# A change to a kernel

A Trainium2 kernel in raw Bass. Each change is traced through the code before it is run; then its result is given, and at the end why.

## The inputs

From the reference program:

~~~python
D_MODEL = 1024
BATCH = 1
SEQ = 512
DEPTH = 2
HEAD_DIM = 64
NSA_HEADS = 8
NSA_KV_GROUPS = 2
NSA_HPG = NSA_HEADS // NSA_KV_GROUPS
CMP_LEN = 32
CMP_STRIDE = 16
CMP_HIDDEN = 256
SEL_BLOCK = 64
SEL_TOPK = 16
WINDOW = 512
NSA_QBLOCK = 64
FORCE_BONUS = 1e4
GLA_HEADS = 4
GLA_DK = 32
GLA_DV = 64
GLA_RANK = 16
GLA_TAU = 16.0
GLA_CHUNK = 64
SG_GROUPS = 4
SG_CH = 64
SG_CHUNK = 128
NSA_W = NSA_HEADS * HEAD_DIM
GLA_W = GLA_HEADS * GLA_DV
SG_W = SG_GROUPS * SG_CH
D_MIX = NSA_W + GLA_W + SG_W
KV_W = NSA_KV_GROUPS * HEAD_DIM
IN_SIZES = (NSA_W, KV_W, KV_W, KV_W, KV_W, KV_W, KV_W, NSA_HEADS * 3,
            GLA_HEADS * GLA_DK, GLA_HEADS * GLA_DK, GLA_W, GLA_RANK, GLA_W, 2 * SG_W)
D_IN = sum(IN_SIZES)
D_FF = -(-8 * D_MODEL // (3 * 256)) * 256
ROPE_THETA = 10000.0
NORM_EPS = 1e-6
DEPTH_2 = 1
GRID_W = 64
D_A = D_MODEL
A_BLOCKS = 16
A_BW = D_A // A_BLOCKS
CONV_W = 4
RG_C = 8.0
N_HEADS = 16
D_B = N_HEADS * HEAD_DIM
WIN_R = 8
WIN_C = 16
EPS = 1e-6
def setup_inputs(seed=0):
    out = dict(first_inputs(seed))
    for name, value in second_inputs(seed + 1).items():
        if name != "x":
            out[name + "_2"] = value
    return out
def setup_inputs(seed=0):
    import zlib
    import numpy as np
    out = dict(_drawn_inputs(seed))
    spreads = {}
    factors = {'attn_norm': 4.469,
     'cmp_pos_k': 8.0,
     'gla_b_up': 5.706,
     'gla_norm': 8.0,
     'sg_ln_g': 8.0,
     'sg_ln_b': 8.0,
     'ffn_norm': 4.712,
     'g_pre_2': 3.258,
     'b_r_f_2': 38.778,
     'b_i_f_2': 27.379,
     'b_r_b_2': 44.263,
     'b_i_b_2': 29.013,
     'rpb_2': 8.0,
     'g_final_2': 8.497,
     'cmp_pos_v': 4.108}
    for name, (base, spread) in spreads.items():
        noise = np.random.default_rng([zlib.crc32(name.encode()), seed]).standard_normal(out[name].shape)
        drawn = base * np.exp(spread * noise) if base else spread * noise
        out[name] = __import__('jax').numpy.asarray(drawn.astype(out[name].dtype))
    for name, factor in factors.items():
        out[name] = (out[name] * factor).astype(out[name].dtype)
    return out
~~~

## The kernel

This version passes the check below. Parts that the changes do not touch are left out, as marked.

~~~python
import concourse.bass as bass
from concourse import mybir
from contextlib import ExitStack
S, D, P = 512, 1024, 128
DEPTH = 2
KT = D // P
NT = S // P
HD = 64
HEADS, GROUPS, BR = 8, 2, 3
CMP_LEN, CMP_STRIDE = 32, 16
NC = (S - CMP_LEN) // CMP_STRIDE + 1
GH, GDK, GDV = 4, 32, 64
TAU = 16.0
# ... lines 14 to 77 left out
VEC, VEC_N = columns([
# ... lines 79 to 113 left out
def build(nc, a_x, a_w, a_cmp, a_mod, a_c, a_const, a_misc, a_vec, a_rgw, a_rpb, a_out):
# ... lines 115 to 123 left out
    with ctx:
# ... lines 125 to 129 left out
        def sb(name, shape, dt=F32):
            n = 4
            for k in shape[1:]:
                n *= k
            t = at(name, shape, dt, place[0])
            place[0] += (n + 31) // 32 * 32
            return t
# ... lines 137 to 146 left out
        vec = sb("vec", [P, VEC_N])
        rstd = sb("rstd", [P, S])
        tmp = sb("tmp", [P, S])
# ... lines 150 to 155 left out
        lam_n = sb("lam_n", [P, 2 * KT])
# ... lines 157 to 163 left out
        after = place[0]
# ... lines 165 to 194 left out
        y_hi, y_lo = a_hi, a_lo
        xc = sb("xc", [P, KT, S])
        merged = at("merged", [P, KT, S], F32, place[0])
        qkv = sb("qkv", [P, 2, 3, S])
        rg = sb("rg", [P, 6, S])
        zs = sb("zs", [P, 2, S])
        P2 = sb("P2", [P, 4, 256])
        PT2 = sb("PT2", [P, 4, 256])
        vW = sb("vW", [P, 8, P])
        asq = sb("asq", [P, S])
# ... lines 205 to 211 stand in the diff
        assert max(end1, end2) <= nc.sbuf_usable_end
        PS = ctx.enter_context(nc.psum_tensor("PS", [P, 8, S], F32))
        decay_sq = [asq[:, :], xpad[:, 0:S]]
        padded = [xpad[:, :], rg[:, 0:2, :].rearrange("p a b -> p (a b)")[:, 0:S + 3]]
# ... lines 216 to 227 left out
        def v_(name):
            return vec[:, VEC[name][0]:VEC[name][1]]
# ... lines 230 to 241 left out
        sums2 = [tmp[:, :], work[:, 4, :]]
# ... lines 243 to 248 left out
        uses = {}
        class Signal:
            def __init__(self, name):
                self.sem, self.n, self.seen = sem(name), 0, {}
            def raised(self):
                self.n += 1
                return self.n
            def seen_by(self, who, k=1):
                self.seen[who] = self.seen.get(who, 0) + k
                return self.seen[who]
# ... lines 259 to 266 left out
        rgw_in = sem("rgw_in")
# ... lines 268 to 274 left out
        dve_chain = Signal("dve_chain")
        act_chain = Signal("act_chain")
        h_hi = Signal("h_hi")
        h_lo = Signal("h_lo")
# ... lines 279 to 298 left out
        to_act = Signal("to_act")
        to_dve = Signal("to_dve")
# ... lines 301 to 316 left out
        gain_ok = Signal("gain_ok")
        shift_ok = Signal("shift_ok")
        pad_ok = Signal("pad_ok")
# ... lines 320 to 325 stand in the diff
        rstd_pool = Signal("rstd_pool")
        last_square = Signal("last_square")
        def filling(name):
            b, k = uses[name]
            return full[b], k + 1
        def emptying(name):
            b, k = uses[name]
            return free[b], k + 1
        def room(name):
            b, k = uses[name]
            return free[b], k
        def emptied(name):
            return free[uses[name][0]]
# ... lines 339 to 347 left out
        def _(pe):
            st = {"n": 0, "sub": 0}
            def claim(name, b):
                uses[name] = (b, fills[b])
                fills[b] += 1
                return fills[b] > 1
# ... lines 354 to 369 left out
            def gemm(name, b, hi, lo, n=KT, fresh=None, midway=None, within=None):
                if claim(name, b):
                    pe.wait_ge(*room(name))
                out = PS[:, b, :]
                for k in range(n):
                    if fresh is not None and k >= fresh:
                        pe.wait_ge(h_lo.sem, h_lo.seen_by("pe"))
# ... lines 377 to 382 left out
            def stats(key, which=0):
                b = (7, 6)[which]
                if claim(key, b):
                    pe.wait_ge(*room(key))
# ... lines 387 to 393 left out
            def one(name, lhsT, rhs, cols=S, rows=P):
                b = aux_bank()
                if claim(name, b):
                    pe.wait_ge(*room(name))
# ... lines 398 to 718 left out
            for m in range(EARLY):
# ... lines 720 to 722 left out
                for k in range(KT):
                    if m == 0:
# ... lines 725 to 727 left out
                        pe.wait_ge(h_lo.sem, h_lo.seen_by("pe"))
# ... lines 729 to 742 left out
            def turn_values(p):
                for hh in range(2):
                    if claim(("vT", p, hh), (7, 4)[hh]):
                        pe.wait_ge(*room(("vT", p, hh)))
                for n in range(8):
                    k0 = LOW[n // 2] * ROWS + n % 2 * P
                    for hh in range(2):
                        r = slice(HD * hh, HD * hh + HD)
                        ins = nc.tensor.transpose(PS[:, (7, 4)[hh], n * HD:(n + 1) * HD], qkv[r, p % 2, 2, k0:k0 + P],
                                                  ident[r, r])
                        if n == 7:
                            ins.then_inc(filling(("vT", p, hh))[0], 1)
            def near_scores(u):
                p, half = divmod(u, 2)
                for hh in range(2):
                    if claim(("S2", u, hh), 2 + hh):
                        pe.wait_ge(*room(("S2", u, hh)))
                for n in range(2):
                    i = 2 * half + n
                    for hh in range(2):
                        r = slice(HD * hh, HD * hh + HD)
                        ins = nc.tensor.matmul(PS[:, 2 + hh, n * 256:(n + 1) * 256],
                                               qkv[r, p % 2, 0, i * P:(i + 1) * P],
                                               qkv[r, p % 2, 1, LOW[i] * ROWS:(LOW[i] + KC) * ROWS],
# ... lines 767 to 769 left out
            def near_turn(u):
                pe.wait_ge(scaled.sem, scaled.seen_by("pe"))
                for r in range(2):
                    if claim(("PT2", u, r), 4 + r):
                        pe.wait_ge(*room(("PT2", u, r)))
                for n in range(8):
                    for r in range(2):
                        q = slice(HD * r, HD * r + HD)
# ... lines 778 to 781 left out
            def near_values(u):
                p, half = divmod(u, 2)
                if half == 0:
                    if claim(("O2", p), 6):
                        pe.wait_ge(*room(("O2", p)))
                if half == 0:
                    for hh in range(2):
                        pe.wait_ge(*emptying(("vT", p, hh)))
# ... lines 790 to 792 left out
                for n in range(2):
                    i = 2 * half + n
                    for c in range(2):
                        for hh in range(2):
                            p0 = HD * hh
                            ins = nc.tensor.matmul(PS[p0:p0 + HD, 6, i * P:(i + 1) * P], vW[:, 2 * i + c, p0:p0 + HD],
# ... lines 799 to 803 left out
                else:
                    ins.then_inc(filling(("O2", p))[0], 1)
            for t in range(KT + 1):
                p = t - 1
                for place_, part in enumerate(("q", "k", "v", "z", "za")):
                    second = 2 * p + 1 if p >= 0 and part == "v" else None
                    if t < KT:
                        gemm((part, t), gb % 2, b_hi, b_lo, within=second)
                        gb += 1
                    else:
                        gemm(("gate", place_), gate_bank(place_), b_hi, b_lo, within=second)
# ... lines 815 to 823 stand in the diff
                        near_values(2 * p)
                        near_turn(2 * p + 1)
                    elif p >= 0 and part == "za":
                        near_values(2 * p + 1)
# ... lines 828 to 842 stand in the diff
                    gemm(("gate", n + AHEAD), gate_bank(n + AHEAD), b_hi, b_lo)
            for m in range(KT):
                gemm(("wo", m), m % 4, b_hi, b_lo, fresh=0 if m == 0 else None)
            pe.wait_ge(sum_ok.sem, sum_ok.seen_by("pe"))
            if claim(("n3",), 7):
                pe.wait_ge(*room(("n3",)))
# ... lines 849 to 860 left out
        def by_row(ap):
            return ap.rearrange("p (r c) -> p r c", c=GRID)
        def by_column(ap):
            return ap.rearrange("p (c r) -> p r c", r=ROWS)
        BIAS_DMAS = 2 * QC
        def load_bias(eng, t, dmas):
            for n in dmas:
# ... lines 868 to 870 left out
                eng.dma_start(bias[c * ROWS:(c + 1) * ROWS, 2 * (t % 2) + hh, :, :], src)\
# ... lines 872 to 874 left out
        def _(act):
            A = nc.scalar.activation
            def load_ln():
                A(warm[:, :], epst[:, 0:1], ACT.Ln).then_inc(act_chain.sem, 1)
                act.wait_ge(act_chain.sem, act_chain.raised())
            def high_part(n):
# ... lines 881 to 883 left out
                A(w_hi[:, n % RING, :, :], raw[:, n % RING, :, :], ACT.Copy).then_inc(high_ok.sem, 1)
                act.wait_ge(high_ok.sem, high_ok.raised())
            def inverse_rms(key, n, dst=None, src=None):
# ... lines 887 to 889 left out
                A(d, PS[:, 7, :] if src is None else src, ACT.Ln, scale=1.0 / n, bias=epst[:, 0:1])\
                    .then_inc(emptied(key), 1)
                act.wait_ge(*emptying(key))
            def square(k):
                if k >= 2 and k != 3:
                    act.wait_ge(sq_used.sem, sq_used.seen_by("act"))
                A(sq[:, k % 2, :], x[:, k, :], ACT.Square).then_inc(squares.sem, 1)
# ... lines 897 to 899 left out
            act.dma_start(vec[:, :], a_vec).then_inc(vec_in, 16)
# ... lines 901 to 906 left out
            for l in range(DEPTH):
                gain = v_("g_attn")[:, l * KT:(l + 1) * KT]
                for k in range(KT):
# ... lines 910 to 913 left out
                    A(a_hi[:, k, :], x[:, k, :], ACT.Copy, scale=gain[:, k:k + 1]).then_inc(h_hi.sem, 1)
                    act.wait_ge(h_hi.sem, h_hi.raised())
                    if l:
                        square(k)
                if l == 0:
                    high_part(1)
                    for k in range(KT):
                        A(work[:, k, :], x[:, k, :], ACT.Square).then_inc(squares.sem, 1)
# ... lines 922 to 925 left out
                A(rstd[:, :], rstd[:, :], ACT.Exp, scale=-0.5).then_inc(rstd_ok.sem, 1)
                act.wait_ge(rstd_ok.sem, rstd_ok.raised())
                act.wait_ge(misc_in, 16 * (l + 1))
                if l == 0:
                    A(lam_z[:, :], v_("lam"), ACT.Abs).then_inc(act_chain.sem, 1)
# ... lines 931 to 933 left out
                def further(name):
                    t = T.get(name)
                    if name in ROTATED:
# ... lines 937 to 939 left out
                        for to in range(0, P, HD // 2):
                            src = to ^ HD // 2
                            scale = (1.0 if to & HD // 2 else -1.0) * (HD ** -0.5 if name[0] == "q" else 1.0)
# ... lines 943 to 1002 left out
                def factor_exps(j):
# ... lines 1004 to 1007 left out
                    A(factors[j][:, 3 * P:4 * P], decay[:, j * P:(j + 1) * P], ACT.Exp,
                      scale=-1.0 / TAU, bias=small[:, 4 + j:5 + j]).then_inc(fexp_ok.sem, 1)
# ... lines 1010 to 1084 left out
                def exps(u):
                    i, br = row_block(u), u % 2
                    w = (i + 1) * P
                    for hh in range(2):
                        act.wait_ge(max_ok.sem, max_ok.seen_by("act"))
                        A(work[:, 2 * br + hh, 0:w], PS[:, 2 * br + hh, 0:w], ACT.Exp, scale=-1.0,
                                       bias=nmax[:, br, hh:hh + 1], accum_out=sums[:, br, hh:hh + 1])\
# ... lines 1092 to 1098 left out
                def compressed_turned(j):
                    act.wait_ge(*filling((l, "PTc", j)))
                    A(PTc[:, j % 2, :], PS[0:64, 7, :], ACT.Copy).then_inc(emptied((l, "PTc", j)), 1)
# ... lines 1102 to 1106 left out
                for u in range(U):
# ... lines 1108 to 1117 left out
                    if u % 8 == 0 and u:
                        t = u // 8 - 1
                        act.wait_ge(*filling((l, "O", t)))
                        A(proj[:, t, :], PS[:, 6, :], ACT.Copy).then_inc(emptied((l, "O", t)), 1)
# ... lines 1122 to 1126 left out
                    if u in BESIDE:
                        name, step = BESIDE[u]
                        if step == "T":
                            act.wait_ge(*filling((l, name, step)))
                            A(proj[:, T[name], :], PS[:, 7, :], ACT.Copy)\
                                .then_inc(emptied((l, name, step)), 1)
                            act.wait_ge(*emptying((l, name, step)))
                    if u == 13:
                        act.wait_ge(to_act.sem, to_act.seen_by("act"))
                        A(small[:, 48:52], small[:, 33:40:2], ACT.Ln, bias=epst[:, 0:1]).then_inc(act_chain.sem, 1)
                        act.wait_ge(act_chain.sem, act_chain.raised())
                        A(small[:, 48:52], small[:, 48:52], ACT.Exp, scale=-0.5).then_inc(to_dve.sem, 1)
                        act.wait_ge(to_dve.sem, to_dve.raised())
# ... lines 1140 to 1146 left out
                    if CONVERT_FROM <= u < CONVERT_FROM + OUT_READY:
                        k = u - CONVERT_FROM
                        A(o_hi[k], mixed[k], ACT.Copy).then_inc(h_hi.sem, 1)
                        act.wait_ge(h_hi.sem, h_hi.raised())
                for k in range(OUT_READY, KT - 1):
                    act.wait_ge(gated_ok.sem, gated_ok.seen_by("act"))
                    A(o_hi[k], mixed[k], ACT.Copy).then_inc(h_hi.sem, 1)
                    act.wait_ge(h_hi.sem, h_hi.raised())
                act.wait_ge(*filling((l, "O", HEADS // 2 - 1)))
                A(o_hi[KT - 1], PS[:, 6, :], ACT.Copy).then_inc(h_hi.sem, 1)
                act.wait_ge(h_hi.sem, h_hi.raised())
                act.dma_start(csil, a_c).then_inc(c_in, 16)
                gain = m_("g_ffn")
                for k in range(KT):
                    act.wait_ge(*emptying((l, "out", k)))
                    A(a_hi[:, k, :], x[:, k, :], ACT.Copy, scale=gain[:, k:k + 1]).then_inc(h_hi.sem, 1)
                    act.wait_ge(h_hi.sem, h_hi.raised())
                    square(k)
                inverse_rms((l, "ss2"), D)
                A(rstd[:, :], rstd[:, :], ACT.Exp, scale=-0.5).then_inc(rstd_ok.sem, 1)
# ... lines 1167 to 1170 left out
                for c in range(FCH):
                    for f in range(FT):
                        act.wait_ge(to_act.sem, to_act.seen_by("act"))
# ... lines 1174 to 1181 left out
                            act.dma_start(mod_w, a_mod[m]).then_inc(mod_in, 16)
                        A(work[:, f % 2, :], work[:, f % 2, :], ACT.Silu).then_inc(to_dve.sem, 1)
                        act.wait_ge(to_dve.sem, to_dve.raised())
# ... lines 1185 to 1190 stand in the diff
                square(k)
                A(work[:, k % 2, :], x[:, k, :], ACT.Square, scale=v_("g_fin1")[:, k:k + 1]).then_inc(squares.sem, 1)
                act.wait_ge(squares.sem, squares.raised())
                A(a_hi[:, k, :], x[:, k, :], ACT.Copy, scale=gainm[:, k:k + 1]).then_inc(h_hi.sem, 1)
                act.wait_ge(h_hi.sem, h_hi.raised())
            load_ln()
            act.wait_ge(*emptying(("n2",)))
            A(tmp[:, :], tmp[:, :], ACT.Ln).then_inc(act_chain.sem, 1)
# ... lines 1199 to 1205 stand in the diff
                act.wait_ge(h_hi.sem, h_hi.raised())
                if k in (2, 6):
                    high_part(BY_ACT[(2, 6).index(k)])
            act.wait_ge(pad_ok.sem, pad_ok.seen_by("act"))
            for m in range(KT):
                row = padded[m % 2]
                if m < EARLY:
                    act.wait_ge(*emptying(("xa", m)))
                    A(row[:, 2:S + 2], row[:, 2:S + 2], A_ID, bias=shifted[:, m:m + 1]).then_inc(act_chain.sem, 1)
                    act.wait_ge(act_chain.sem, act_chain.raised())
                else:
                    act.wait_ge(conv_ok.sem, m - 1)
                    act.wait_ge(*filling(("xa", m)))
                    A(row[:, 2:S + 2], PS[:, m % 4, :], ACT.Copy).then_inc(emptied(("xa", m)), 1)
                    act.wait_ge(*emptying(("xa", m)))
                A(xc[:, m, :], row[:, 0:S], A_ID, scale=v_("conv_w")[:, m:m + 1], bias=v_("conv_b")[:, m:m + 1])\
# ... lines 1222 to 1226 left out
            A(rstd[:, :], rstd[:, :], ACT.Exp, scale=-0.5).then_inc(rstd_ok.sem, 1)
            act.wait_ge(rstd_ok.sem, rstd_ok.raised())
            def near_exps(u):
# ... lines 1230 to 1232 left out
                for i in range(4):
                    if i % 2 == 0:
                        act.wait_ge(max_ok.sem, max_ok.seen_by("act"))
                    ins = A(P2[:, i, :], PS[:, 2 + i // 2, i % 2 * 256:(i % 2 + 1) * 256], ACT.Exp, scale=-1.0,
                            bias=sm2[:, i:i + 1], accum_out=sm2[:, 4 + i:5 + i])
# ... lines 1238 to 1240 left out
                    else:
                        ins.then_inc(act_chain.sem, 1)
                        act.wait_ge(act_chain.sem, act_chain.raised())
            def near_turned(u):
                if u % 2:
                    act.wait_ge(pv_done.sem, PV_FIRST + u // 2 + 1)
                act.wait_ge(*filling(("PT2", u, 0)))
# ... lines 1248 to 1253 stand in the diff
                act.wait_ge(*filling(("gate", n)))
                A(gate_tile(n), PS[:, uses[("gate", n)][0], :], ACT.Sigmoid).then_inc(emptied(("gate", n)), 1)
                act.wait_ge(*emptying(("gate", n)))
# ... lines 1257 to 1275 stand in the diff
                        merging_gate(n)
                if p >= 0:
# ... lines 1278 to 1281 left out
                    for d in range(2):
                        act.wait_ge(to_act.sem, to_act.seen_by("act"))
                        A(rg[:, 4 + d, :], rg[:, 4 + d, :], ACT.Sqrt).then_inc(to_dve.sem, 1)
                        act.wait_ge(to_dve.sem, to_dve.raised())
                if t < KT:
                    if t >= 2:
                        act.wait_ge(*emptying(("O2", t - 2)))
                    act.wait_ge(*filling(("z", t)))
                    A(zs[:, t % 2, :], PS[:, uses[("z", t)][0], :], ACT.Silu)\
                        .then_inc(emptied(("z", t)), 1)
                    act.wait_ge(*emptying(("z", t)))
# ... lines 1293 to 1326 stand in the diff
                if n == KT + 2:
                    act.wait_ge(*filling(("prod", KT - 1)))
                    for k in range(KT):
                        A(y_hi[:, k, :], xc[:, k, :], ACT.Copy).then_inc(h_hi.sem, 1)
                        act.wait_ge(h_hi.sem, h_hi.raised())
            for m in range(KT):
                act.wait_ge(to_act.sem, to_act.seen_by("act"))
                A(b_hi[:, m, :], merged[:, m, :], ACT.Copy).then_inc(h_hi.sem, 1)
                act.wait_ge(h_hi.sem, h_hi.raised())
            for k in range(KT):
# ... lines 1337 to 1339 left out
                else:
                    act.wait_ge(sq_used.sem, sq_used.seen_by("act"))
                    A(sq[:, k % 2, :], x[:, k, :], ACT.Square).then_inc(last_square.sem, 1)
                    act.wait_ge(last_square.sem, last_square.raised())
                if k in POOL_ENDS:
                    A(xc[:, k, :], x[:, k, :], ACT.Copy, scale=v_("g_fin2")[:, k:k + 1]).then_inc(act_chain.sem, 1)
                    act.wait_ge(act_chain.sem, act_chain.raised())
            inverse_rms(("n3",), D)
            A(PS[:, 6, :], rstd[:, :], ACT.Exp, scale=-0.5).then_inc(rstd_ok.sem, 1)
            act.wait_ge(rstd_ok.sem, rstd_ok.raised())
            A(rstd[:, :], rstd[:, :], ACT.Exp, scale=-0.5).then_inc(rstd_pool.sem, 1)
            act.wait_ge(rstd_pool.sem, rstd_pool.raised())
        @block.vector
        def _(dve):
            V = nc.vector
            TT, TS, STT, CP = V.tensor_tensor, V.tensor_scalar, V.scalar_tensor_tensor, V.tensor_copy
            V.memset(proj[:, T["gate"], :], 0.0).then_inc(dve_chain.sem, 1)
# ... lines 1357 to 1359 left out
            V.memset(epst[:, :], EPS).then_inc(eps_ok.sem, 1)
            dve.wait_ge(eps_ok.sem, eps_ok.raised())
            V.memset(kblk[:, :, :], 0.0).then_inc(dve_chain.sem, 1)
            dve.wait_ge(dve_chain.sem, dve_chain.raised())
            V.memset(vblk[:, :, :], 0.0).then_inc(blocks_ok.sem, 1)
            dve.wait_ge(blocks_ok.sem, blocks_ok.raised())
            V.memset(Pc[:, :, :, :], 0.0).then_inc(dve_chain.sem, 1)
# ... lines 1367 to 1371 left out
            def add_squares(k, end=KT - 1):
                dve.wait_ge(squares.sem, squares.seen_by("dve"))
                if k:
                    ins = TT(sums2[0], sq[:, 0, :] if k == 1 else sums2[0], sq[:, k % 2, :], ALU.add)
# ... lines 1376 to 1381 left out
            def add_twin_squares(k):
                for which in range(2):
                    dve.wait_ge(squares.sem, squares.seen_by("dve"))
                    first, second = (sq[:, 0, :], sq[:, 1, :]) if which == 0 else (work[:, 0, :], work[:, 1, :])
                    if k:
                        ins = TT(sums2[which], first if k == 1 else sums2[which], second if k % 2 else first, ALU.add)
# ... lines 1388 to 1396 left out
            def low_normed(k, gain):
                dve.wait_ge(h_hi.sem, h_hi.seen_by("dve"))
                STT(a_lo[:, k, :], x[:, k, :], gain[:, k:k + 1], a_hi[:, k, :].bitcast(F32),
                    ALU.mult, ALU.subtract).then_inc(h_lo.sem, 1)
                dve.wait_ge(h_lo.sem, h_lo.raised())
            def modulation():
                TT(modv[:, :], modv[:, :], v_("b_c"), ALU.add).then_inc(dve_chain.sem, 1)
                dve.wait_ge(dve_chain.sem, dve_chain.raised())
                STT(gainm[:, :], modv[:, KT:2 * KT], 1.0, v_("g_pre"), ALU.add, ALU.mult).then_inc(dve_chain.sem, 1)
# ... lines 1406 to 1410 left out
                TT(shift[:, :, 1], modv[:, 0:KT], shift[:, :, 0].bitcast(F32), ALU.subtract).then_inc(dve_chain.sem, 1)
# ... lines 1412 to 1416 left out
            for l in range(DEPTH):
# ... lines 1418 to 1634 left out
                def scale(u):
# ... lines 1636 to 1826 left out
            TS(tmp[:, :], PS[:, 7, :], EPS / D, EPS * EPS, ALU.mult, ALU.add).then_inc(dve_chain.sem, 1)
            dve.wait_ge(dve_chain.sem, dve_chain.raised())
            dve.wait_ge(*filling(("n2",)))
            STT(tmp[:, :], PS[:, 6, :], 1.0 / D, tmp[:, :], ALU.mult, ALU.add).then_inc(emptied(("n2",)), 1)
            dve.wait_ge(*emptying(("n2",)))
            for row in padded:
                V.memset(row[:, 0:2], 0.0).then_inc(dve_chain.sem, 1)
# ... lines 1834 to 1840 left out
            dve.wait_ge(to_dve.sem, to_dve.seen_by("dve"))
            for k in range(KT + 1):
                if k < KT:
                    STT(xc[:, k, :], x[:, k, :], gainm[:, k:k + 1], tmp[:, :], ALU.mult, ALU.mult)\
                        .then_inc(to_act.sem, 1)
                    dve.wait_ge(to_act.sem, to_act.raised())
                if k:
                    j = k - 1
                    dve.wait_ge(h_hi.sem, h_hi.seen_by("dve"))
                    STT(b_lo[:, j, :], xc[:, j, :], modv[:, j:j + 1], b_hi[:, j, :].bitcast(F32),
                        ALU.add, ALU.subtract).then_inc(h_lo.sem, 1)
                    dve.wait_ge(h_lo.sem, h_lo.raised())
            dve.wait_ge(*filling(("shift",)))
            V.tensor_reduce(shifted[:, :], PS[:, 4, 0:2 * EARLY].rearrange("p (m c) -> p m c", c=2), AX.X, ALU.add)\
                .then_inc(emptied(("shift",)), 1)
            dve.wait_ge(*emptying(("shift",)))
            def scaled_early(m):
                dve.wait_ge(*filling(("xa", m)))
                TT(padded[m % 2][:, 2:S + 2], PS[:, m % 4, :], tmp[:, :], ALU.mult).then_inc(emptied(("xa", m)), 1)
# ... lines 1860 to 1862 left out
            for m in range(KT):
# ... lines 1864 to 1866 left out
                for j in range(1, 4):
                    ins = STT(xc[:, m, :], padded[m % 2][:, j:j + S], cw[:, j * KT + m:j * KT + m + 1], xc[:, m, :],
                              ALU.mult, ALU.add)
# ... lines 1870 to 1876 left out
            def near_maxima(u):
# ... lines 1878 to 1880 left out
                for n in range(2):
# ... lines 1882 to 1884 left out
                    TT(s, s, bias[:, 2 * (p % 2):2 * (p % 2) + 2, ::-1, off:off + KC], ALU.add).then_inc(dve_chain.sem, 1)
                    dve.wait_ge(dve_chain.sem, dve_chain.raised())
                for hh in range(2):
                    for n in range(2):
                        s = PS[:, 2 + hh, n * 256:(n + 1) * 256].rearrange("p (c r) -> p c r", r=ROWS)
                        mask = nm[:, 2 * half + n, :].unsqueeze(2).to_broadcast([P, KC, ROWS])
                        ins = V.tensor_tensor_reduce(s, s, mask, -1.0, -2 * NEG_MASK, ALU.add, ALU.min,
# ... lines 1892 to 1897 left out
            def near_scale(u):
                for hh in range(2):
                    dve.wait_ge(*emptying(("S2", u, hh)))
                V.reciprocal(sm2[:, 8:12], sm2[:, 4:8]).then_inc(dve_chain.sem, 1)
                dve.wait_ge(dve_chain.sem, dve_chain.raised())
                TT(P2[:, :, :], P2[:, :, :], sm2[:, 8:12].unsqueeze(2).to_broadcast([P, 4, 256]), ALU.mult)\
                    .then_inc(scaled.sem, 1)
                dve.wait_ge(scaled.sem, scaled.raised())
            def near_turned(u):
                if u % 2:
                    dve.wait_ge(pv_done.sem, PV_FIRST + u // 2 + 1)
                dve.wait_ge(*filling(("PT2", u, 1)))
# ... lines 1910 to 1915 stand in the diff
                dve.wait_ge(to_act.sem, to_act.raised())
            def recurrence(p, d):
                a, i_, e = rg[:, 2 * d, :], rg[:, 2 * d + 1, :], rg[:, 4 + d, :]
                TT(i_, i_, xc[:, p, :], ALU.mult).then_inc(dve_chain.sem, 1)
                dve.wait_ge(dve_chain.sem, dve_chain.raised())
                dve.wait_ge(to_dve.sem, to_dve.seen_by("dve"))
# ... lines 1922 to 1933 stand in the diff
                    dve.wait_ge(*filling(("q", t)))
# ... lines 1935 to 1940 stand in the diff
                        STT(x[:, k, :], x[:, k, :], v_("g_fin1")[:, k:k + 1], rstd[:, :], ALU.mult, ALU.mult)\
                            .then_inc(dve_chain.sem, 1)
                        dve.wait_ge(dve_chain.sem, dve_chain.raised())
# ... lines 1944 to 1954 stand in the diff
                        decay_factor(0)
                    near_turned(2 * p)
                    near_scale(2 * p + 1)
                    if t == KT:
                        near_turned(2 * p + 1)
                        dve.wait_ge(to_dve.sem, to_dve.seen_by("dve", 2))
# ... lines 1961 to 1966 left out
                    TT(tmp[:, :], rg[:, 4, :], rg[:, 5, :], ALU.add).then_inc(dve_chain.sem, 1)
                    dve.wait_ge(dve_chain.sem, dve_chain.raised())
                    TT(tmp[:, :], tmp[:, :], sq[:, p % 2, :], ALU.mult).then_inc(to_act.sem, 1)
                    dve.wait_ge(to_act.sem, to_act.raised())
                    dve.wait_ge(*filling(("O2", p)))
                    dve.wait_ge(*emptying(("z", p)))
# ... lines 1973 to 1982 stand in the diff
                    .then_inc(h_lo.sem, 1)
                dve.wait_ge(h_lo.sem, h_lo.raised())
            for n in range(2 * KT):
# ... lines 1986 to 1990 left out
                else:
                    m = n - KT
                    TT(tmp[:, :], PS[:, 2 + n % 2, :], gate_tile(n), ALU.mult).then_inc(emptied(("prod", n)), 1)
                    dve.wait_ge(*emptying(("prod", n)))
                    TT(merged[:, m, :], merged[:, m, :], tmp[:, :], ALU.add).then_inc(to_act.sem, 1)
                    dve.wait_ge(to_act.sem, to_act.raised())
                if n == KT - 1:
                    for t in range(KT):
                        dve.wait_ge(h_hi.sem, h_hi.seen_by("dve"))
                        TT(y_lo[:, t, :], xc[:, t, :], y_hi[:, t, :].bitcast(F32), ALU.subtract)\
                            .then_inc(h_lo.sem, 1)
                        dve.wait_ge(h_lo.sem, h_lo.raised())
# ... lines 2003 to 2005 left out
                elif n > LOW_FROM:
# ... lines 2007 to 2009 left out
            for m in range(KT):
                key = ("wo", m)
                dve.wait_ge(*filling(key))
                STT(x[:, m, :], PS[:, m % 4, :], gate[:, m:m + 1], x[:, m, :], ALU.mult, ALU.add)\
# ... lines 2014 to 2018 left out
            for k in range(KT):
                if k not in POOL_ENDS:
                    STT(xc[:, k, :], x[:, k, :], v_("g_fin2")[:, k:k + 1], PS[:, 6, :], ALU.mult, ALU.mult)\
# ... lines 2022 to 2024 left out
        def _(pool):
# ... lines 2026 to 2031 left out
            def split(n, hi_parts, lo_parts, by_constant):
# ... lines 2033 to 2039 left out
                for h in range(hi_parts):
                    k = slice(h * each, (h + 1) * each)
# ... lines 2042 to 2128 left out
def kernel(**inputs):
# ... lines 2130 to 2200 left out
    vec = np.zeros((P, VEC_N), f32)
# ... lines 2202 to 2212 left out
    rgw = np.zeros((KT, P, 4, P), f32)
# ... lines 2214 to 2246 left out
        elif kind in ("gate", "up"):
# ... lines 2248 to 2275 left out
~~~

## The check

Each version is built for the chip and then run in the instruction-level simulator with its race detector on. The run must end, and the outputs must be finite and agree with the reference within bounds. A version can fail by a data race, a semaphore race, a deadlock, NaN or inf, wrong values, a read of memory that it has not written, or a refusal by the build. The simulator fills memory that was never written with NaN and refuses most reads of bytes that still belong to an earlier tile.

## Change 1, to the kernel above

~~~diff
--- before.py
+++ after.py
@@ -205,7 +205,7 @@
         end2 = place[0]
         place[0] = (tail + 31) // 32 * 32
         xpad = sb("xpad", [P, S + 3])
-        rgw = sb("rgw", [P, 4, P])
+        rgw = sb("rgw", [P, 4 * HD])
         bias = sb("bias", [P, 4, ROWS, RW])
         sm2 = sb("sm2", [P, 12])
         assert place[0] <= tail + (CONST_N - CONST["cos"][0]) * 4
@@ -320,6 +320,7 @@
         conv_begun = Signal("conv_begun")
         conv_ok = Signal("conv_ok")
         out_ok = Signal("out_ok")
+        scanned = Signal("scanned")
         causal_ok = Signal("causal_ok")
         high_ok = Signal("high_ok")
         out_pool = sem("out_pool")
@@ -815,9 +816,14 @@
                     if p >= 0 and part == "q":
                         pe.wait_ge(*emptying(("q", p)))
                         pe.wait_ge(*emptying(("k", p)))
-                        pe.wait_ge(*emptying(("v", p)))
-                        turn_values(p)
                         near_scores(2 * p)
+                        if t == KT:
+                            pe.wait_ge(*emptying(("v", p)))
+                            turn_values(p)
+                    elif p >= 0 and part == "k":
+                        if t < KT:
+                            pe.wait_ge(*emptying(("v", p)))
+                            turn_values(p)
                     elif p >= 0 and part == "v":
                         near_turn(2 * p)
                     elif p >= 0 and part == "z":
@@ -828,15 +834,20 @@
                         if t == KT:
                             gemm(("gate", AHEAD - 1), gate_bank(AHEAD - 1), b_hi, b_lo)
                 if t < KT:
-                    pe.wait_ge(rgw_in, 16 * (t + 1))
+                    pe.wait_ge(rgw_in, 32 * (t + 1))
                     if t == 0:
                         pe.wait_ge(conv_ok.sem, conv_ok.seen_by("pe", KT))
-                    for m in range(4):
-                        if claim(("rg", t, m), (7, 4, 5, 2)[m]):
-                            pe.wait_ge(*room(("rg", t, m)))
-                        ins = nc.tensor.matmul(PS[:, uses[("rg", t, m)][0], :], rgw[:, m, :], xc[:, t, :],
-                                               start=True, stop=True)
-                        ins.then_inc(filling(("rg", t, m))[0], 1)
+                    for d in range(2):
+                        for h in range(2):
+                            key = ("rg", t, d, h)
+                            if claim(key, (2, 7, 4, 5)[2 * d + h]):
+                                pe.wait_ge(*room(key))
+                        for h in range(2):
+                            key = ("rg", t, d, h)
+                            r = slice(HD * h, HD * h + HD)
+                            ins = nc.tensor.matmul(PS[:, uses[key][0], :], rgw[r, d * P:(d + 1) * P], xc[r, t, :],
+                                                   start=True, stop=True)
+                            ins.then_inc(filling(key)[0], 1)
             for n in range(2 * KT):
                 gemm(("prod", n), 2 + n % 2, y_hi, y_lo, fresh=0 if n % KT == 0 else None)
                 if n + AHEAD < 2 * KT:
@@ -1185,6 +1196,10 @@
                         act.wait_ge(to_act.sem, to_act.seen_by("act"))
                         A(f_hi[:, f, :], work[:, 4 + f % 2, :], ACT.Copy).then_inc(h_hi.sem, 1)
                         act.wait_ge(h_hi.sem, h_hi.raised())
+            def load_gates(t):
+                for h in range(2):
+                    r = slice(HD * h, HD * h + HD)
+                    act.dma_start(rgw[r, :].rearrange("p (m c) -> p m c", c=HD), a_rgw[t][r, :, r]).then_inc(rgw_in, 16)
             act.wait_ge(gain_ok.sem, gain_ok.seen_by("act"))
             for k in range(KT):
                 act.wait_ge(*emptying((DEPTH - 1, "d", FCH - 1, k)))
@@ -1199,7 +1214,7 @@
             act.wait_ge(act_chain.sem, act_chain.raised())
             A(tmp[:, :], tmp[:, :], ACT.Exp, scale=-0.5).then_inc(to_dve.sem, 1)
             act.wait_ge(to_dve.sem, to_dve.raised())
-            act.dma_start(rgw[:, :, :], a_rgw[0]).then_inc(rgw_in, 16)
+            load_gates(0)
             for k in range(KT):
                 act.wait_ge(to_act.sem, to_act.seen_by("act"))
                 A(b_hi[:, k, :], xc[:, k, :], A_ID, bias=modv[:, k:k + 1]).then_inc(h_hi.sem, 1)
@@ -1248,6 +1263,30 @@
                 A(PT2[:, 0:2, :], PS[:, 4, :].rearrange("p (n c) -> p n c", c=256), ACT.Copy)\
                     .then_inc(emptied(("PT2", u, 0)), 1)
                 act.wait_ge(*emptying(("PT2", u, 0)))
+            def gate_exps(t):
+                for d in range(2):
+                    lc = d * KT + t
+                    A(rg[:, 2 * d, :], rg[:, 2 * d, :], ACT.Exp, scale=lam_n[:, lc:lc + 1])\
+                        .then_inc(act_chain.sem, 1)
+                    act.wait_ge(act_chain.sem, act_chain.raised())
+                    A(decay_sq[d], rg[:, 2 * d, :], ACT.Square).then_inc(to_dve.sem, 1)
+                    act.wait_ge(to_dve.sem, to_dve.raised())
+            def keep(name, part, t):
+                act.wait_ge(*filling((name, t)))
+                A(by_column(qkv[:, t % 2, part, :]), by_row(PS[:, uses[(name, t)][0], :]), ACT.Copy)\
+                    .then_inc(emptied((name, t)), 1)
+                act.wait_ge(*emptying((name, t)))
+            def values_turned(p):
+                if p:
+                    act.wait_ge(*filling(("O2", p - 1)))
+                act.wait_ge(*filling(("vT", p, 0)))
+                A(vW[:, :, 0:HD], PS[:, 7, :].rearrange("p (n c) -> p n c", c=HD), ACT.Copy)\
+                    .then_inc(emptied(("vT", p, 0)), 1)
+                act.wait_ge(*emptying(("vT", p, 0)))
+            def high_gated(p):
+                act.wait_ge(to_act.sem, to_act.seen_by("act"))
+                A(y_hi[:, p, :], tmp[:, :], ACT.Copy).then_inc(h_hi.sem, 1)
+                act.wait_ge(h_hi.sem, h_hi.raised())
             def merging_gate(n):
                 if n >= 4:
                     act.wait_ge(*emptying(("prod", n - 4)))
@@ -1257,19 +1296,17 @@
             for t in range(KT + 1):
                 p = t - 1
                 if p >= 0:
-                    if p:
-                        act.wait_ge(*filling(("O2", p - 1)))
-                    act.wait_ge(*filling(("vT", p, 0)))
-                    A(vW[:, :, 0:HD], PS[:, 7, :].rearrange("p (n c) -> p n c", c=HD), ACT.Copy)\
-                        .then_inc(emptied(("vT", p, 0)), 1)
-                    act.wait_ge(*emptying(("vT", p, 0)))
+                    if t == KT:
+                        values_turned(p)
                     near_exps(2 * p)
+                    gate_exps(p)
                 if t < KT:
-                    for part, name in ((1, "k"), (2, "v")):
-                        act.wait_ge(*filling((name, t)))
-                        A(by_column(qkv[:, t % 2, part, :]), by_row(PS[:, uses[(name, t)][0], :]), ACT.Copy)\
-                            .then_inc(emptied((name, t)), 1)
-                        act.wait_ge(*emptying((name, t)))
+                    keep("k", 1, t)
+                    if p >= 0:
+                        values_turned(p)
+                    keep("v", 2, t)
+                    if t:
+                        load_gates(t)
                 else:
                     act.wait_ge(*emptying(("O2", p - 1)))
                     for n in range(2):
@@ -1293,34 +1330,37 @@
                 if p >= 0:
                     if t < KT:
                         near_turned(2 * p + 1)
-                    act.wait_ge(to_act.sem, to_act.seen_by("act"))
-                    A(y_hi[:, p, :], tmp[:, :], ACT.Copy).then_inc(h_hi.sem, 1)
-                    act.wait_ge(h_hi.sem, h_hi.raised())
+                    else:
+                        high_gated(p)
                 if t < KT:
                     act.wait_ge(*filling(("za", t)))
                     A(sq[:, t % 2, :], PS[:, uses[("za", t)][0], :], ACT.Silu)\
                         .then_inc(emptied(("za", t)), 1)
                     act.wait_ge(*emptying(("za", t)))
-                    for m in range(4):
-                        col = VEC["b_gate"][0] + m * KT + t
-                        act.wait_ge(*filling(("rg", t, m)))
-                        A(rg[:, m, :], PS[:, uses[("rg", t, m)][0], :], ACT.Sigmoid, bias=vec[:, col:col + 1])\
-                            .then_inc(emptied(("rg", t, m)), 1)
-                        act.wait_ge(*emptying(("rg", t, m)))
-                    if t + 1 < KT:
-                        act.dma_start(rgw[:, :, :], a_rgw[t + 1]).then_inc(rgw_in, 16)
+                    for d in range(2):
+                        if p >= 0:
+                            act.wait_ge(scanned.sem, scanned.seen_by("act"))
+                        for h in range(2):
+                            key = ("rg", t, d, h)
+                            act.wait_ge(*filling(key))
+                            to = slice(HD * h, HD * h + HD)
+                            for g in range(2):
+                                m = 2 * d + g
+                                col = VEC["b_gate"][0] + m * KT + t
+                                ins = A(rg[to, m, :], PS[HD * g:HD * g + HD, uses[key][0], :], ACT.Sigmoid,
+                                        bias=vec[to, col:col + 1])
+                                if g == 0:
+                                    ins.then_inc(act_chain.sem, 1)
+                                    act.wait_ge(act_chain.sem, act_chain.raised())
+                            ins.then_inc(emptied(key), 1)
+                            act.wait_ge(*emptying(key))
+                    if p >= 0:
+                        high_gated(p)
                     for d in range(2):
                         lc = d * KT + t
                         A(rg[:, 4 + d, :], rg[:, 2 * d, :], ACT.Tanh, scale=lam_p[:, lc:lc + 1])\
                             .then_inc(act_chain.sem, 1)
                         act.wait_ge(act_chain.sem, act_chain.raised())
-                    for d in range(2):
-                        lc = d * KT + t
-                        A(rg[:, 2 * d, :], rg[:, 2 * d, :], ACT.Exp, scale=lam_n[:, lc:lc + 1])\
-                            .then_inc(act_chain.sem, 1)
-                        act.wait_ge(act_chain.sem, act_chain.raised())
-                        A(decay_sq[d], rg[:, 2 * d, :], ACT.Square).then_inc(to_dve.sem, 1)
-                        act.wait_ge(to_dve.sem, to_dve.raised())
             act.wait_ge(*emptying(("O2", KT - 1)))
             for n in range(2, 2 * KT):
                 merging_gate(n)
@@ -1910,6 +1950,10 @@
                 CP(PT2[:, 2:4, :], PS[:, 5, :].rearrange("p (n c) -> p n c", c=256))\
                     .then_inc(emptied(("PT2", u, 1)), 1)
                 dve.wait_ge(*emptying(("PT2", u, 1)))
+            def low_gated(p):
+                dve.wait_ge(h_hi.sem, h_hi.seen_by("dve"))
+                TT(y_lo[:, p, :], tmp[:, :], y_hi[:, p, :].bitcast(F32), ALU.subtract).then_inc(h_lo.sem, 1)
+                dve.wait_ge(h_lo.sem, h_lo.raised())
             def decay_factor(d):
                 e = rg[:, 4 + d, :]
                 STT(e, decay_sq[d], 1.0, e, ALU.add, ALU.mult).then_inc(to_act.sem, 1)
@@ -1922,12 +1966,12 @@
                 TT(i_, i_, e, ALU.mult).then_inc(dve_chain.sem, 1)
                 dve.wait_ge(dve_chain.sem, dve_chain.raised())
                 if d == 0:
-                    V.tensor_tensor_scan(e, a, i_, 0.0, ALU.mult, ALU.add).then_inc(dve_chain.sem, 1)
-                    dve.wait_ge(dve_chain.sem, dve_chain.raised())
+                    V.tensor_tensor_scan(e, a, i_, 0.0, ALU.mult, ALU.add).then_inc(scanned.sem, 1)
+                    dve.wait_ge(scanned.sem, scanned.raised())
                 else:
                     V.tensor_tensor_scan(e[:, ::-1], a[:, ::-1], i_[:, ::-1], 0.0, ALU.mult, ALU.add)\
-                        .then_inc(dve_chain.sem, 1)
-                    dve.wait_ge(dve_chain.sem, dve_chain.raised())
+                        .then_inc(scanned.sem, 1)
+                    dve.wait_ge(scanned.sem, scanned.raised())
             for t in range(KT + 1):
                 p = t - 1
                 if t < KT:
@@ -1935,6 +1979,8 @@
                     TS(by_column(qkv[:, t % 2, 0, :]), by_row(PS[:, uses[("q", t)][0], :]), HD ** -0.5, None, ALU.mult)\
                         .then_inc(emptied(("q", t)), 1)
                     dve.wait_ge(*emptying(("q", t)))
+                if p >= 1:
+                    low_gated(p - 1)
                 if t == 0:
                     dve.wait_ge(rstd_ok.sem, rstd_ok.seen_by("dve"))
                     for k in range(KT):
@@ -1944,11 +1990,11 @@
                 if p >= 0:
                     dve.wait_ge(bias_in[p % 2], 16 * 2 * QC * (p // 2 + 1))
                     near_maxima(2 * p)
+                    near_scale(2 * p)
                     dve.wait_ge(*filling(("vT", p, 1)))
                     CP(vW[:, :, HD:P], PS[:, 4, :].rearrange("p (n c) -> p n c", c=HD))\
                         .then_inc(emptied(("vT", p, 1)), 1)
                     dve.wait_ge(*emptying(("vT", p, 1)))
-                    near_scale(2 * p)
                     near_maxima(2 * p + 1)
                     if t < KT:
                         dve.wait_ge(to_dve.sem, to_dve.seen_by("dve", 2))
@@ -1973,10 +2019,8 @@
                     TT(by_row(xc[:, p, :]), by_column(PS[:, 6, :]), by_row(zs[:, p % 2, :]), ALU.mult)\
                         .then_inc(emptied(("O2", p)), 1)
                     dve.wait_ge(*emptying(("O2", p)))
-                    dve.wait_ge(h_hi.sem, h_hi.seen_by("dve"))
-                    TT(y_lo[:, p, :], tmp[:, :], y_hi[:, p, :].bitcast(F32), ALU.subtract)\
-                        .then_inc(h_lo.sem, 1)
-                    dve.wait_ge(h_lo.sem, h_lo.raised())
+                    if t == KT:
+                        low_gated(p)
             def low_merged(m):
                 dve.wait_ge(h_hi.sem, h_hi.seen_by("dve"))
                 TT(b_lo[:, m, :], merged[:, m, :], b_hi[:, m, :].bitcast(F32), ALU.subtract)\
~~~

### Trace

1. Inventory, hunk by hunk.
- `rgw` shrinks from `[P, 4, P]` to `[P, 4 * HD]` (2048 to 1024 bytes per partition). `bias` and `sm2` move down 1024 bytes.
- New signal `scanned`.
- PE: `near_scores(2 * p)` now precedes `turn_values(p)`. For t < KT the latter follows the "k" gemm.
- PE: the gate product becomes four K=64 matmuls per t, keys `("rg", t, d, h)`, banks 2, 7, 4, 5; `rgw_in` counts 32 per t.
- ACT: `load_gates`, two DMAs per t.
- ACT: `gate_exps`, `keep`, `values_turned` and `high_gated` are split out and moved; sigmoids are per half; ACT waits on `scanned`.
- DVE: `low_gated` is deferred to the next trip, `near_scale(2 * p)` precedes the vT copy, and the scans raise `scanned`.

2. Values of the new product. `a_rgw[t][r, :, r]` is the 64 by 64 diagonal block of each of four gates. A_BLOCKS = 16 with A_BW = 64 gives two blocks per 128 channels, so the off-diagonal blocks should be zero; the line filling `rgw` on the host is left out. Column m*64+c of `rgw` holds gate m. `rgw[r, d * P:(d + 1) * P]` is therefore gates 2d and 2d+1, and output partitions 64g to 64g+63 of bank (d, h) are gate 2d+g for channels 64h onward. ACT reads `PS[HD * g:HD * g + HD, ...]` and writes `rg[to, m, :]` with `to` = half h, m = 2d+g, bias `vec[to, col]`. For d=1, h=1, g=0: bank 5, partitions 0–63, to rg[64:128, 2], bias of gate 2. The indices agree.

3. Operand legality. lhsT and rhs both start at partition 0 or 64, both are the F32 default of `sb`, and N = 512 fills one bank. Row tiles 0 and 64 can overlap, and the Trainium skill's PSUM page forbids two row tiles in one bank at once. Here h=0 and h=1 use banks 2/7 and 4/5. Could an earlier matmul on another row tile still hold such a bank? Each key that follows an earlier fill waits `room(key)`, so the earlier contents were emptied after their fill was signalled. ACT shifts partitions 64g to 64h, both multiples of 32. The bias begins at the output's partitions rather than the input's; the Trainium skill does not say whether that matters for ScalarE, which is a small residue.

4. `rgw_in`. Two DMAs add 16 each; PE waits `32 * (t + 1)`: 32, 64, ..., 256. Could load t+1 fill in for load t? `load_gates(t)` for t ≥ 1 follows ACT's trip t-1, where `filling` of all four rg keys was awaited. PE had then passed 32t and finished reading `rgw`. Only the full total lets a wait pass, and the overwrite is ordered.

5. Moved addresses. The former `rgw` occupied tail+2080 to 4128 (xpad is 2060 bytes, rounded to 2080). `bias` now starts at tail+3104, over constants. Is a constant there alive when `bias` is first loaded? The first load and its wait are left out, as is the constant order, so this stays an unseen spot. The total only shrinks, so the space assert holds.

6. `rg` lifetime. At trip t, p = t-1, ACT runs `gate_exps(p)` on rg[0] and rg[2]. Tanh, which needs the un-exponentiated sigmoid, ran at the end of trip p. Then the sigmoids of t overwrite rg[2d] and rg[2d+1]. Their last reader is scan d of p, closed by `act.wait_ge(scanned.sem, scanned.seen_by("act"))`: at t=1 values 1, 2; at t=7 values 13, 14. This assumes `recurrence(p, 0)` precedes `recurrence(p, 1)`; those calls are left out. Tanh overwrites rg[4], rg[5], last read by the tmp sum. `high_gated(p)` stands before Tanh and waits for the tmp product's `to_act`, which DVE issues after waiting for that sum. At t=0 the conv's `padded[1]` uses rg[0:2]; PE's `conv_ok` wait precedes its rg fill, so this is ordered too.

7. Signal counts. `to_act` from DVE per p: two decay factors, then the tmp product. ACT: two Sqrt waits, then `high_gated`. The order matches. `to_dve`: two squares, then two Sqrts; DVE takes two, then one per recurrence. `h_hi`: `high_gated(0..7)` raises one each; `low_gated` runs at t=2..8 for 0..6, then 7 at t=KT. Eight against eight.

8. `tmp`, `sq` and `decay_sq`. DVE next writes `tmp` in trip t+1 after `low_gated`, which waited for ACT's copy, so both readers are finished. sq[t%2] was last read by the product of t-2, and ACT passed `high_gated(t-2)` in trip t-1. `decay_sq` was last read by the decay factors of p-1, seen through ACT's Sqrt waits.

9. Cycle hunt, middle trip t=3, p=2. PE: q, `near_scores(4)`, k, `turn_values(2)`, v with scores 5 inside, `near_turn(4)`, z, `near_values(4)`, `near_turn(5)`, za, `near_values(5)`, rg 3. DVE: q copied, `low_gated(1)` (ACT's trip 2 supplies it), maxima 4, then `near_scale(4)`, needing ACT's `near_exps(4)`, first on ACT's list. ACT: exps, gate exps, k, vT(2,0), v. PE's k gemm needs the bank of za(2), already emptied. vT banks 7 and 4 need rg(2,0,1) and rg(2,1,0), emptied in ACT's trip 2. Gemm v needs q's bank, emptied by DVE first. `near_turn(4)` needs `scaled` and bank 4, which DVE empties after scaling. No circle. ACT's wait on `scanned` at the rg stage needs only the Sqrts, earlier on ACT.

10. Last trip. ACT: `values_turned(7)`, `near_exps(14)`, `gate_exps(7)`. PE: `near_scores(14)` then `turn_values(7)`, with banks 7 and 4 freed by rg 7. DVE's maxima 14 precede its vT copy; PE's turn does not need that scale. First trip: p = -1 skips all moved work, and `load_gates(0)` keeps its old place.

11. vW and qkv slots. ACT's vW half waits for O2(p-1); DVE waited for O2(p-1) in its previous trip. keep("v", t) overwrites the slot read by `turn_values(t-2)`, which ACT saw through `filling(("vT", t-2, 0))`. That is hh=0 only, but the last hh=1 transpose, n=7, is issued after the signalling one. Could it still be reading? ACT also waited for `O2(t-3)` and later for PT2 fills and the rg fills of trip t-1, all issued after it on PE, whose matmuls complete in order. Closed.

12. Weighing. No printed line shows a fault. Riskiest is the reuse of `rg` by the early sigmoids, closed by the `scanned` wait together with `high_gated(p)` before Tanh. The unseen residue includes the new `bias` address over old constants and the half-partition bias operand. The forecast is a pass.

Verdict before the run: it passes the check (chance of passing: 82 in 100).

### Result

The version passed the check.

## Why change 1 passed

A near version failed with a data race:

~~~text
RaceCondition: Single-core race (core 0)
WRITE(rg_101) without proper synchronization with prior op READ(rg_101) which is DVE instruction #1303, but this WRITE is only synchronized with DVE instructions through #1300.
Prior Instruction I-16675 : DVE TensorScalarPtr wait:S[dve_chain]>=319 out=[dt.float32@rg_101_set+3071:[[3072, 128], [-1, 512]]] in=[dt.float32@rg_101_set+1535:[[3072, 128], [-1, 512]], 0, dt.float32@rg_101_set+2047:[[3072, 128], [-1, 512]]] op0=AluOpType.mult reverse0=False op1=AluOpType.add reverse1=False apply_transpose=False is_tensor_scalar_addr=False is_scalar_tensor_tensor=True is_tensor_tensor_scan=True negate_second_output=False  update:S[dve_chain]++1
[cut]
~~~

From that version to this one:

~~~diff
--- before.py
+++ after.py
@@ -321,4 +321,5 @@
         conv_ok = Signal("conv_ok")
         out_ok = Signal("out_ok")
+        scanned = Signal("scanned")
         causal_ok = Signal("causal_ok")
         high_ok = Signal("high_ok")
@@ -1338,4 +1339,6 @@
                     act.wait_ge(*emptying(("za", t)))
                     for d in range(2):
+                        if p >= 0:
+                            act.wait_ge(scanned.sem, scanned.seen_by("act"))
                         for h in range(2):
                             key = ("rg", t, d, h)
@@ -1352,4 +1355,6 @@
                             ins.then_inc(emptied(key), 1)
                             act.wait_ge(*emptying(key))
+                    if p >= 0:
+                        high_gated(p)
                     for d in range(2):
                         lc = d * KT + t
@@ -1357,6 +1362,4 @@
                             .then_inc(act_chain.sem, 1)
                         act.wait_ge(act_chain.sem, act_chain.raised())
-                    if p >= 0:
-                        high_gated(p)
             act.wait_ge(*emptying(("O2", KT - 1)))
             for n in range(2, 2 * KT):
@@ -1964,10 +1967,10 @@
                 dve.wait_ge(dve_chain.sem, dve_chain.raised())
                 if d == 0:
-                    V.tensor_tensor_scan(e, a, i_, 0.0, ALU.mult, ALU.add).then_inc(dve_chain.sem, 1)
-                    dve.wait_ge(dve_chain.sem, dve_chain.raised())
+                    V.tensor_tensor_scan(e, a, i_, 0.0, ALU.mult, ALU.add).then_inc(scanned.sem, 1)
+                    dve.wait_ge(scanned.sem, scanned.raised())
                 else:
                     V.tensor_tensor_scan(e[:, ::-1], a[:, ::-1], i_[:, ::-1], 0.0, ALU.mult, ALU.add)\
-                        .then_inc(dve_chain.sem, 1)
-                    dve.wait_ge(dve_chain.sem, dve_chain.raised())
+                        .then_inc(scanned.sem, 1)
+                    dve.wait_ge(scanned.sem, scanned.raised())
             for t in range(KT + 1):
                 p = t - 1
~~~

The easiest place to break is the reuse of `rg`. Eight half-partition sigmoids per trip now fill slots 0 to 3 through `rg[to, m, :]` while DVE may still be scanning the previous trip's values in the same slots. ACT's earlier waits cover the decay factors, not the d=1 scan. The rule comes from the message: the overwriting write must be ordered after the prior read.

In the near version, the prior operation reads `rg` backwards from elements 1535 and 2047, which are slots 2 and 3, and writes slot 5 ending at 3071. That is the d=1 scan, DVE #1303, while the write was ordered only through #1300. The writer is not named; it is likely a d=1 sigmoid, since `rg[to, m, :]` with m = 2 or 3 covers those slots.

The passing version lets each scan raise `scanned`, and before the sigmoids of d runs `act.wait_ge(scanned.sem, scanned.seen_by("act"))`: 1 and 2 at t=1, 13 and 14 at t=7.

A second overwrite sat beside it: Tanh writes slots 4 and 5, which the `tmp` sum reads. `high_gated(p)` after Tanh would leave that pair unordered; it now stands before Tanh and waits on the `to_act` raised after that sum. The printed part of the message does not report this second pair, so that failure is inferred.

On a chip. No chip run of this version is shown, and a pass in the simulator leaves that open.

The trace in hindsight. Step 6 decided it, finding both the `scanned` wait and `high_gated` before Tanh; the order of the two recurrences rested on left-out calls.

Step 9 is false in "needs only the Sqrts": the scans also sit behind `near_turned(2 * p)` and `near_scale(2 * p + 1)` on DVE, so they need PE's PT2 fill and ACT's exps too. Those come earlier, and no circle follows.

Step 11 is false in "`O2(t-3)`" being among fills "all issued after it": that fill ends in trip t-2, before `turn_values(t-2)` in trip t-1. The PT2 and rg fills of trip t-1 do come after it, and so does O2(t-2), awaited inside `values_turned(t-1)` ahead of `keep("v", 2, t)`.

Steps 2 and 5 left the host's `rgw` and the first `bias` load open. The pass settles those, and step 3's bias operand, for the checker only.

To carry over. When a producer is moved ahead so that it refills a buffer in the same trip in which another engine consumes the old contents, find for each slot its last reader and a wait on an increment raised by that reader or by a later compute instruction of its engine. Check scratch slots written next, such as those Tanh fills, in the same way.
